# A change to a kernel

A Trainium2 kernel in Tile. Each change is traced through the code before it is run; then its result is given, and at the end why.

## The reference

~~~python
import jax, jax.numpy as jnp
from jax import lax
import numpy as np
D_MODEL = 1024
BATCH = 1
SEQ = 1024
DEPTH = 1
HEAD_DIM = 64
W_CONV = D_MODEL // 2
W_ATTN = D_MODEL - W_CONV
N_CONV_GROUPS = W_CONV // HEAD_DIM
N_ATTN_HEADS = W_ATTN // HEAD_DIM
CONV_K = 3
D_FF = 4 * D_MODEL
PLE_DIM = 256
Q_BLOCK = 128
EPS = 1e-6
IN_COLS = 3 * W_CONV + 3 * W_ATTN
kernel_name = "hymba_shortconv_stickbreaking_hybrid"
def rmsnorm(x, g):
    xf = x.astype(jnp.float32)
    y = xf * lax.rsqrt(jnp.mean(xf * xf, axis=-1, keepdims=True) + EPS)
    return (y * g.astype(jnp.float32)).astype(x.dtype)
def head_rmsnorm(y, g):
    b, s, w = y.shape
    yf = y.astype(jnp.float32).reshape(b, s, w // HEAD_DIM, HEAD_DIM)
    yf = yf * lax.rsqrt(jnp.mean(yf * yf, axis=-1, keepdims=True) + EPS)
    return (yf.reshape(b, s, w) * g.astype(jnp.float32)).astype(y.dtype)
def short_gated_conv(b_gate, c_gate, u, w_conv):
    v = c_gate * u
    y = lax.conv_general_dilated(
        v, w_conv[:, None, :].astype(v.dtype),
        window_strides=(1,), padding=[(CONV_K - 1, 0)],
        dimension_numbers=('NWC', 'WIO', 'NWC'),
        feature_group_count=v.shape[-1])
    return b_gate * y
def stick_breaking_attention(q, k, v):
    b, h, s, dh = q.shape
    n_blk = s // Q_BLOCK
    scale = dh ** -0.5
    qb = q.reshape(b, h, n_blk, Q_BLOCK, dh).transpose(2, 0, 1, 3, 4)
    kf = k.astype(jnp.float32)
    vf = v.astype(jnp.float32)
    key_pos = jnp.arange(s)
    def one_block(args):
        qi, blk = args
        z = jnp.einsum('bhqd,bhkd->bhqk', qi.astype(jnp.float32), kf) * scale
        q_pos = blk * Q_BLOCK + jnp.arange(Q_BLOCK)
        mask = key_pos[None, :] < q_pos[:, None]
        log_keep = jnp.where(mask, jax.nn.log_sigmoid(-z), 0.0)
        suffix = lax.cumsum(log_keep, axis=3, reverse=True) - log_keep
        a = jnp.where(mask, jnp.exp(jax.nn.log_sigmoid(z) + suffix), 0.0)
        return jnp.einsum('bhqk,bhkd->bhqd', a, vf)
    out = lax.map(one_block, (qb, jnp.arange(n_blk)))
    return out.transpose(1, 2, 0, 3, 4).reshape(b, h, s, dh).astype(q.dtype)
def setup_inputs(seed: int = 0) -> dict:
    key = jax.random.key(seed)
    ks = jax.random.split(key, 20)
    f32 = jnp.float32
    def nrm(k, shape, fan_in):
        return jax.random.normal(k, shape, f32) * (fan_in ** -0.5)
    def gain(k, shape):
        return 1.0 + 0.02 * jax.random.normal(k, shape, f32)
    return {
        "x": jax.random.normal(ks[0], (BATCH, SEQ, D_MODEL), f32),
        "p": jax.random.normal(ks[1], (DEPTH, BATCH, SEQ, PLE_DIM), f32),
        "g_mix": gain(ks[2], (DEPTH, D_MODEL)),
        "w_in": nrm(ks[3], (DEPTH, D_MODEL, IN_COLS), D_MODEL),
        "conv_w": nrm(ks[4], (DEPTH, CONV_K, W_CONV), CONV_K),
        "g_conv_out": gain(ks[5], (DEPTH, W_CONV)),
        "g_attn_out": gain(ks[6], (DEPTH, W_ATTN)),
        "w_out": nrm(ks[7], (DEPTH, W_CONV + W_ATTN, D_MODEL), W_CONV + W_ATTN),
        "g_mlp": gain(ks[8], (DEPTH, D_MODEL)),
        "w_up": nrm(ks[9], (DEPTH, D_MODEL, D_FF), D_MODEL),
        "w_down": nrm(ks[10], (DEPTH, D_FF, D_MODEL), D_FF),
        "g_ple": gain(ks[11], (DEPTH, D_MODEL)),
        "w_ple_gate": nrm(ks[12], (DEPTH, D_MODEL, D_MODEL), D_MODEL),
        "w_ple_proj": nrm(ks[13], (DEPTH, PLE_DIM, D_MODEL), PLE_DIM),
        "g_final": gain(ks[14], (D_MODEL,)),
    }
def reference(x, p, g_mix, w_in, conv_w, g_conv_out, g_attn_out, w_out, g_mlp, w_up, w_down,
              g_ple, w_ple_gate, w_ple_proj, g_final):
    b, s, _ = x.shape
    splits = [W_CONV, 2 * W_CONV, 3 * W_CONV, 3 * W_CONV + W_ATTN, 3 * W_CONV + 2 * W_ATTN]
    h = x
    for i in range(DEPTH):
        a = rmsnorm(h, g_mix[i])
        proj = a @ w_in[i]
        cb, cc, cu, q, k, v = jnp.split(proj, splits, axis=-1)
        conv_out = head_rmsnorm(short_gated_conv(cb, cc, cu, conv_w[i]), g_conv_out[i])
        to_heads = lambda t: t.reshape(b, s, N_ATTN_HEADS, HEAD_DIM).transpose(0, 2, 1, 3)
        attn = stick_breaking_attention(to_heads(q), to_heads(k), to_heads(v))
        attn = head_rmsnorm(attn.transpose(0, 2, 1, 3).reshape(b, s, W_ATTN), g_attn_out[i])
        h = h + jnp.concatenate([conv_out, attn], axis=-1) @ w_out[i]
        m = rmsnorm(h, g_mlp[i])
        h = h + jnp.square(jax.nn.relu(m @ w_up[i])) @ w_down[i]
        gate = jax.nn.sigmoid(rmsnorm(h, g_ple[i]) @ w_ple_gate[i])
        h = h + gate * (p[i] @ w_ple_proj[i])
    return rmsnorm(h, g_final)
_first_inputs = setup_inputs
def setup_inputs(seed=0):
    import zlib
    import numpy as np
    out = dict(_first_inputs(seed))
    spreads = {}
    factors = {'g_conv_out': 5.269, 'g_attn_out': 5.317, 'g_mlp': 4.081, 'g_ple': 8.0, 'g_final': 2.88}
    for name, (base, spread) in spreads.items():
        noise = np.random.default_rng([zlib.crc32(name.encode()), seed]).standard_normal(out[name].shape)
        drawn = base * np.exp(spread * noise) if base else spread * noise
        out[name] = __import__('jax').numpy.asarray(drawn.astype(out[name].dtype))
    for name, factor in factors.items():
        out[name] = (out[name] * factor).astype(out[name].dtype)
    return out
_narrow_inputs = setup_inputs
def setup_inputs(seed=0):
    out = dict(_narrow_inputs(seed))
    wider = {'g_conv_out': 3.87, 'g_attn_out': 3.86, 'g_ple': 12.0, 'g_final': 3.25}
    for name, times in wider.items():
        mean = out[name].mean()
        out[name] = (mean + times * (out[name] - mean)).astype(out[name].dtype)
    return out
_drawn_inputs = setup_inputs
def setup_inputs(seed=0):
    import zlib
    import numpy as np
    out = dict(_drawn_inputs(seed))
    spreads = {}
    factors = {}
    for name, (base, spread) in spreads.items():
        noise = np.random.default_rng([zlib.crc32(name.encode()), seed]).standard_normal(out[name].shape)
        drawn = base * np.exp(spread * noise) if base else spread * noise
        out[name] = __import__('jax').numpy.asarray(drawn.astype(out[name].dtype))
    for name, factor in factors.items():
        out[name] = (out[name] * factor).astype(out[name].dtype)
    return out
~~~

## The kernel

This version passes the check below.

~~~python
from collections import deque
from contextlib import ExitStack
import concourse.bass as bass
import concourse.tile as tile
from concourse import mybir
from concourse.masks import make_identity
from concourse._compat import with_exitstack
F32 = mybir.dt.float32
F32R = mybir.dt.float32r
AF = mybir.ActivationFunctionType
ALU = mybir.AluOpType
P = 128
S = 1024
D = 1024
KT = D // P
HB = 512
NH = S // HB
EPS = 1e-6
AHEAD = 1
def MULT_DVE(s0, n):
    return True
class Units:
    def __init__(self, pool, sizes):
        self.pool = pool
        self.free_q = {}
        self.n = 0
        self.count = 0
        for g, k in sizes.items():
            self.free_q[g] = deque(range(self.n, self.n + k))
            self.n += k
    def get(self, group, dtype, shape=(P, S)):
        i = self.free_q[group].popleft()
        self.count += 1
        t = self.pool.tile(list(shape), dtype, name=f"u{self.count}", tag=f"u{i}")
        return (t, i, group)
    def put(self, u, group=None):
        self.free_q[group or u[2]].append(u[1])
    def move(self, src, dst, k):
        for _ in range(k):
            self.free_q[dst].append(self.free_q[src].popleft())
def f32(ap):
    return ap.bitcast(F32)
@with_exitstack
def hybrid_layer_kernel(ctx: ExitStack, tc: tile.TileContext, x, p, g_mix, w_in, conv_w, g_conv_out,
                        g_attn_out, w_out, g_mlp, w_up, w_down, g_ple, w_ple_gate, w_ple_proj,
                        g_final, out):
    nc = tc.nc
    x, p, w_in, conv_w, w_out, w_up, w_down, w_gate, w_proj, out = (
        x[0], p[0, 0], w_in[0], conv_w[0], w_out[0], w_up[0], w_down[0], w_ple_gate[0], w_ple_proj[0], out[0])
    const = ctx.enter_context(tc.tile_pool(name="const", bufs=1))
    small = ctx.enter_context(tc.tile_pool(name="small", bufs=4))
    upool = ctx.enter_context(tc.tile_pool(name="units", bufs=1))
    psum = ctx.enter_context(tc.tile_pool(name="psum", bufs=1, space=bass.MemoryType.PSUM))
    dpool = ctx.enter_context(tc.tile_pool(name="dram", bufs=1, space=bass.MemoryType.DRAM))
    U = Units(upool, {"A": 16, "VY": 10, "QK": 9, "T": 8, "W": 5, "C": 2})
    PS_BUFS = {"mm": 2, "z": 2, "tr": 2, "av": 2}
    def bank(tag):
        return psum.tile([P, HB], F32, name="ps_" + tag, tag=tag, bufs=PS_BUFS[tag])
    ident = const.tile([P, P], F32, name="ident")
    make_identity(nc, ident)
    headmean = const.tile([P, 2], F32, name="headmean")
    nc.vector.memset(headmean, 0.0)
    nc.vector.memset(headmean[0:64, 0:1], 1.0 / 64)
    nc.vector.memset(headmean[64:128, 1:2], 1.0 / 64)
    future = const.tile([P, HB], F32, name="future")
    nc.vector.memset(future, 0.0)
    nc.vector.memset(future[:, HB - P:HB], 1.0)
    nc.gpsimd.affine_select(out=future[:, HB - P:HB], in_=future[:, HB - P:HB], pattern=[[1, P]],
                            compare_op=ALU.is_ge, fill=0.0, base=0, channel_multiplier=-1)
    mhalf = const.tile([P, 16], F32, name="mhalf")
    nc.vector.memset(mhalf, -0.5)
    G_MIX, G_MLP, G_PLE, G_CONV, G_ATTN, CW = 0, 8, 16, 24, 28, 32
    gc = const.tile([P, 44], F32, name="gc")
    def load_gains():
        rows_u = U.get("C", F32, (P, S))
        rows = rows_u[0][0:44, 0:P]
        nc.sync.dma_start(out=rows[0:8], in_=g_mix[0].rearrange("(k p) -> k p", p=P))
        nc.sync.dma_start(out=rows[8:16], in_=g_mlp[0].rearrange("(k p) -> k p", p=P))
        nc.sync.dma_start(out=rows[16:24], in_=g_ple[0].rearrange("(k p) -> k p", p=P))
        nc.sync.dma_start(out=rows[24:28], in_=g_conv_out[0].rearrange("(k p) -> k p", p=P))
        nc.sync.dma_start(out=rows[28:32], in_=g_attn_out[0].rearrange("(k p) -> k p", p=P))
        nc.sync.dma_start(out=rows[32:44], in_=conv_w.rearrange("c (k p) -> (c k) p", p=P))
        gt = bank("tr")
        nc.tensor.transpose(gt[:, 0:44], rows, ident[0:44, 0:44])
        nc.vector.tensor_copy(out=gc, in_=gt[:, 0:44])
        U.put(rows_u)
    def split(raw, hi, lo):
        nc.scalar.copy(out=hi, in_=raw)
        nc.vector.tensor_tensor(out=lo, in0=raw, in1=f32(hi), op=ALU.subtract)
    def rstd_of(src, junk):
        ms = small.tile([P, 1], F32, name="ms")
        nc.scalar.activation(junk, src, AF.Square, accum_out=ms)
        me = small.tile([P, 1], F32, name="me")
        nc.gpsimd.tensor_scalar(out=me, in0=ms, scalar1=1.0 / D, scalar2=EPS, op0=ALU.mult, op1=ALU.add)
        rs = small.tile([P, 1], F32, name="rs")
        nc.gpsimd.tensor_tensor(out=rs, in0=me, in1=mhalf[:, 0:1], op=ALU.pow)
        return rs
    def norm_rows(src, dst):
        rs = rstd_of(src, dst)
        nc.vector.tensor_scalar(out=dst, in0=src, scalar1=rs, scalar2=None, op0=ALU.mult)
    def transposed(rows, gcol, hi, lo):
        for d in range(KT):
            tp = bank("tr")
            for i in range(4):
                nc.tensor.transpose(tp[:, i * P:(i + 1) * P], rows[i][:, d * P:(d + 1) * P], ident)
            h = hi[d // 2][:, d % 2, :]
            g = gc[:, gcol + d:gcol + d + 1]
            nc.scalar.activation(h, tp, AF.Copy, scale=g)
            nc.vector.scalar_tensor_tensor(out=lo[d // 2][:, d % 2, :], in0=tp, scalar=g, in1=f32(h),
                                           op0=ALU.mult, op1=ALU.subtract)
    def act_units(group):
        hi = [U.get(group, F32R, (P, 2, HB)) for _ in range(4)]
        lo = [U.get(group, F32R, (P, 2, HB)) for _ in range(4)]
        return hi, lo
    def tiles(us):
        return [u[0] for u in us]
    def product(ps, ops):
        n = 3 * len(ops)
        i = 0
        for (lh, ll, rh, rl) in ops:
            for a, b in ((lh, rh), (lh, rl), (ll, rh)):
                nc.tensor.matmul(ps, a, b, start=(i == 0), stop=(i == n - 1))
                i += 1
    pp_d = dpool.tile([S, D], F32, name="pp_d")
    def ple_projection():
        wr = U.get("W", F32, (P, S))
        wr2 = U.get("W", F32, (P, S))
        pin = [U.get("T", F32, (P, 4, 256)) for _ in range(2)]
        for h in range(2):
            nc.sync.dma_start(out=pin[h][0], in_=p[h * HB:(h + 1) * HB].rearrange("(t p) e -> p t e", p=P))
        nc.scalar.dma_start(out=wr[0], in_=w_proj[0:P])
        nc.scalar.dma_start(out=wr2[0], in_=w_proj[P:2 * P])
        load_gains()
        wph, wpl = [], []
        for r in (wr, wr2):
            a, b = U.get("W", F32R), U.get("W" if r is wr else "QK", F32R)
            split(r[0], a[0], b[0])
            wph.append(a)
            wpl.append(b)
        ph = [U.get("QK", F32R) for _ in range(2)]
        pl = [U.get("QK", F32R) for _ in range(2)]
        for h in range(2):
            for e in range(2):
                tp = bank("tr")
                for i in range(4):
                    nc.tensor.transpose(tp[:, i * P:(i + 1) * P], pin[h][0][:, i, e * P:(e + 1) * P], ident)
                sl = slice(h * HB, (h + 1) * HB)
                nc.scalar.copy(out=ph[e][0][:, sl], in_=tp)
                nc.vector.tensor_tensor(out=pl[e][0][:, sl], in0=tp, in1=f32(ph[e][0][:, sl]), op=ALU.subtract)
        for u in pin:
            U.put(u)
        U.put(wr)
        U.put(wr2)
        yield
        for tt in range(8):
            ts_ = slice(tt * P, (tt + 1) * P)
            st = U.get("T", F32)
            for dh in range(2):
                ds_ = slice(dh * HB, (dh + 1) * HB)
                ps = bank("mm")
                product(ps, [(ph[e][0][:, ts_], pl[e][0][:, ts_], wph[e][0][:, ds_], wpl[e][0][:, ds_])
                             for e in range(2)])
                nc.scalar.copy(out=st[0][:, ds_], in_=ps)
            nc.sync.dma_start(out=pp_d[ts_], in_=st[0])
            U.put(st)
            yield
        for u in wph + wpl + ph + pl:
            U.put(u)
    ple = ple_projection()
    next(ple)
    aTh, aTl = [], []
    for h in range(NH):
        a, b = act_units("A")
        aTh.append(a)
        aTl.append(b)
    xs = []
    for i in range(8):
        xt = U.get("VY", F32)
        nc.sync.dma_start(out=xt[0], in_=x[i * P:(i + 1) * P])
        xs.append(xt)
    wv_raw = []
    for k in range(4):
        r = U.get("QK", F32, (P, 2, HB))
        nc.sync.dma_start(out=r[0], in_=w_in[k * 256:(k + 1) * 256, 2560:3072].rearrange("(t p) c -> p t c", p=P))
        wv_raw.append(r)
    def norm_half_x(h):
        rows = []
        for i in range(4):
            xn = xs[4 * h + i]
            jk = U.get("C", F32)
            rs = rstd_of(xn[0], jk[0])
            U.put(jk)
            nc.vector.tensor_scalar(out=xn[0], in0=xn[0], scalar1=rs, scalar2=None, op0=ALU.mult)
            rows.append(xn[0])
        transposed(rows, G_MIX, tiles(aTh[h]), tiles(aTl[h]))
    norm_half_x(0)
    for _ in range(4):
        next(ple, None)
    norm_half_x(1)
    for _ in range(5):
        next(ple, None)
    for u in xs:
        U.put(u)
    def aT(h, d, part):
        src = (aTh if part == 0 else aTl)[h]
        return src[d // 2][0][:, d % 2, :]
    wvh, wvl = [], []
    for k in range(4):
        a, b = U.get("T", F32R, (P, 2, HB)), U.get("W", F32R, (P, 2, HB))
        split(wv_raw[k][0], a[0], b[0])
        wvh.append(a)
        wvl.append(b)
        U.put(wv_raw[k])
    V = [[U.get("VY", F32R, (P, 4, 2, P)) for _ in range(2)] for _ in range(4)]
    for st in range(8):
        h, off = st // 4, (st % 4) * P
        ps = bank("mm")
        product(ps, [(aT(h, d, 0)[:, off:off + P], aT(h, d, 1)[:, off:off + P],
                      wvh[d // 2][0][:, d % 2, :], wvl[d // 2][0][:, d % 2, :]) for d in range(KT)])
        for pr in range(4):
            vt = V[pr][st // 4][0][:, st % 4].rearrange("p a (b c) -> p (a b) c", c=64)
            src = ps[:, pr * P:(pr + 1) * P].rearrange("p (a c) -> p a c", c=64)
            hi, lo = vt[:, 0:4:3, :], vt[:, 1:3, :]
            nc.scalar.copy(out=hi, in_=src)
            nc.vector.tensor_tensor(out=lo, in0=src, in1=f32(hi), op=ALU.subtract)
    for u in wvh + wvl:
        U.put(u)
    def load_cols(w, col, group="W"):
        r = U.get(group, F32, (P, KT, P))
        nc.sync.dma_start(out=r[0], in_=w[:, col:col + P].rearrange("(t p) c -> p t c", p=P))
        return r
    def split_cols(r, group="W"):
        hi, lo = U.get(group, F32R, (P, KT, P)), U.get(group, F32R, (P, KT, P))
        split(r[0], hi[0], lo[0])
        U.put(r)
        return hi, lo
    def proj_bank(w2, h, tag="mm", act=None):
        ps = bank(tag)
        get = act or aT
        product(ps, [(w2[0][0][:, d, :], w2[1][0][:, d, :], get(h, d, 0), get(h, d, 1)) for d in range(KT)])
        return ps
    class Stream:
        def __init__(self, cols, w):
            self.cols, self.w = deque(cols), w
            self.raw, self.ready = deque(), deque()
            self._load()
            self._split()
        def _load(self):
            if self.cols:
                self.raw.append(load_cols(self.w, self.cols.popleft()))
        def _split(self):
            if self.raw:
                self.ready.append(split_cols(self.raw.popleft()))
                self._load()
        def next(self):
            self._split()
            return self.ready.popleft()
        def done(self, w2):
            for u in w2:
                U.put(u)
    qcols = lambda pr: [1536 + pr * P, 2048 + pr * P]
    ccols = lambda j: [512 + j * P, 1024 + j * P, j * P]
    order = []
    for pr in range(4):
        if pr == 0:
            order += qcols(0)
        order += ccols(pr)
        if pr < 3:
            order += qcols(pr + 1)
    stream = Stream(order, w_in)
    QK = {}
    def qk_projection(pr):
        w2 = stream.next()
        Q = [U.get("QK", F32R) for _ in range(2)]
        K = [[U.get("QK", F32R) for _ in range(2)] for _ in range(2)]
        QK[pr] = (Q, K)
        for h in range(NH):
            ps = proj_bank(w2, h)
            sl = slice(h * HB, (h + 1) * HB)
            for hd in range(2):
                src = ps[hd * 64:hd * 64 + 64]
                hi = Q[hd][0][hd * 64:hd * 64 + 64, sl]
                lo = Q[hd][0][64 - hd * 64:128 - hd * 64, sl]
                nc.scalar.activation(hi, src, AF.Copy, scale=0.125)
                nc.vector.scalar_tensor_tensor(out=lo, in0=src, scalar=0.125, in1=f32(hi),
                                               op0=ALU.mult, op1=ALU.subtract)
            yield
        stream.done(w2)
        w2 = stream.next()
        for h in range(NH):
            ps = proj_bank(w2, h)
            sl = slice(h * HB, (h + 1) * HB)
            for hd in range(2):
                src = ps[hd * 64:hd * 64 + 64]
                own = slice(hd * 64, hd * 64 + 64)
                oth = slice(64 - hd * 64, 128 - hd * 64)
                K1, K2 = K[hd][0][0], K[hd][1][0]
                nc.scalar.copy(out=K1[own, sl], in_=src)
                nc.scalar.copy(out=K1[oth, sl], in_=src)
                nc.vector.tensor_tensor(out=K2[own, sl], in0=src, in1=f32(K1[own, sl]), op=ALU.subtract)
                nc.vector.tensor_tensor(out=K2[oth, sl], in0=src, in1=f32(K1[own, sl]), op=ALU.subtract)
            yield
        stream.done(w2)
    Y = {}
    def head_norm(y, gcol):
        sq = U.get("C", F32)
        nc.scalar.activation(sq[0], y, AF.Square)
        st = bank("tr")
        for t in range(8):
            nc.tensor.matmul(st[:, 2 * t:2 * t + 2], sq[0][:, t * P:(t + 1) * P], headmean, start=True, stop=True)
        ms = small.tile([P, 16], F32, name="hms")
        nc.vector.tensor_scalar(out=ms, in0=st[:, 0:16], scalar1=EPS, scalar2=None, op0=ALU.add)
        rs = small.tile([P, 16], F32, name="hrs")
        nc.gpsimd.tensor_tensor(out=rs, in0=ms, in1=mhalf, op=ALU.pow)
        nc.vector.tensor_copy(out=sq[0].rearrange("p (a b) -> p a b", b=64),
                              in_=rs.unsqueeze(2).broadcast_to([P, 16, 64]))
        for h in range(NH):
            r = bank("tr")
            for t in range(4):
                nc.tensor.transpose(r[:, t * P:(t + 1) * P], sq[0][:, (4 * h + t) * P:(4 * h + t + 1) * P], ident)
            sl = slice(h * HB, (h + 1) * HB)
            nc.vector.scalar_tensor_tensor(out=y[:, sl], in0=y[:, sl], scalar=gc[:, gcol:gcol + 1], in1=r,
                                           op0=ALU.mult, op1=ALU.mult)
        U.put(sq)
    def conv_tile(j):
        y = U.get("VY", F32)
        Y[j] = y
        cv = U.get("C", F32)
        v = cv[0]
        w2 = stream.next()
        for h in range(NH):
            ps = proj_bank(w2, h)
            nc.scalar.copy(out=v[:, h * HB:(h + 1) * HB], in_=ps)
            yield
        stream.done(w2)
        w2 = stream.next()
        for h in range(NH):
            sl = slice(h * HB, (h + 1) * HB)
            ps = proj_bank(w2, h)
            nc.vector.tensor_tensor(out=v[:, sl], in0=ps, in1=v[:, sl], op=ALU.mult)
            yield
        stream.done(w2)
        tap = lambda k: gc[:, CW + 4 * k + j:CW + 4 * k + j + 1]
        nc.gpsimd.tensor_scalar(out=y[0], in0=v, scalar1=tap(2), scalar2=1.0, op0=ALU.mult, op1=ALU.mult)
        nc.vector.scalar_tensor_tensor(out=y[0][:, 1:], in0=v[:, :S - 1], scalar=tap(1), in1=y[0][:, 1:],
                                       op0=ALU.mult, op1=ALU.add)
        nc.vector.scalar_tensor_tensor(out=y[0][:, 2:], in0=v[:, :S - 2], scalar=tap(0), in1=y[0][:, 2:],
                                       op0=ALU.mult, op1=ALU.add)
        U.put(cv)
        w2 = stream.next()
        for h in range(NH):
            sl = slice(h * HB, (h + 1) * HB)
            ps = proj_bank(w2, h)
            nc.vector.tensor_tensor(out=y[0][:, sl], in0=ps, in1=y[0][:, sl], op=ALU.mult)
            yield
        stream.done(w2)
        head_norm(y[0], G_CONV + j)
    def attend_front(pr, hd, c):
        Q, K = QK[pr]
        q, k1, k2 = Q[hd][0], K[hd][0][0], K[hd][1][0]
        both = c < 2
        if both:
            ku, bu = U.get("T", F32), U.get("T", F32)
        views, units = [], []
        for i, tb in enumerate((2 * c, 2 * c + 1)):
            n = P * (tb + 1)
            if both:
                keep, beta = ku[0][:, i * HB:i * HB + n], bu[0][:, i * HB:i * HB + n]
            else:
                ku, bu = U.get("T", F32), U.get("T", F32)
                keep, beta = ku[0][:, 0:n], bu[0][:, 0:n]
            for s0 in ((HB, 0) if n > HB else (0,)):
                s1 = min(s0 + HB, n)
                z = bank("z")
                for j, k in enumerate((k1, k2)):
                    nc.tensor.matmul(z[:, :s1 - s0], q[:, tb * P:(tb + 1) * P], k[:, s0:s1],
                                     start=(j == 0), stop=(j == 1))
                nc.scalar.activation(keep[:, s0:s1], z[:, :s1 - s0], AF.Sigmoid, scale=-1.0)
                nc.scalar.activation(beta[:, s0:s1], z[:, :s1 - s0], AF.Sigmoid)
                rev = keep[:, s0:s1][:, ::-1]
                if s1 == n:
                    w = s1 - s0
                    dg = beta[:, n - P:n]
                    nc.gpsimd.affine_select(out=dg, in_=dg, pattern=[[-1, P]], compare_op=ALU.is_gt, fill=0.0,
                                            base=0, channel_multiplier=1)
                    nc.vector.tensor_tensor_scan(out=rev, data0=rev, data1=future[:, HB - w:HB][:, ::-1],
                                                 initial=1.0, op0=ALU.mult, op1=ALU.max)
                    e = n - 1
                else:
                    nc.vector.tensor_tensor_scan(out=rev, data0=rev, data1=rev, initial=keep[:, s1:s1 + 1],
                                                 op0=ALU.mult, op1=ALU.bypass)
                    e = s1
                (nc.vector if MULT_DVE(s0, n) else nc.gpsimd).tensor_tensor(
                    out=beta[:, s0:e], in0=beta[:, s0:e], in1=keep[:, s0 + 1:e + 1], op=ALU.mult)
            views.append(beta)
            if not both:
                U.put(ku)
                units.append(bu)
        if both:
            U.put(ku)
            units.append(bu)
        return views, units
    def attend_back(pr, hd, c, a):
        y = Y[4 + pr][0]
        av = bank("av")[:, 0:256]
        n = 2 * c + 2
        for jp in range(c + 1):
            tp = bank("tr")
            diag = jp == c
            blocks = [(2 * jp, 0), (2 * jp, 1)] + ([] if diag else [(2 * jp + 1, 0)]) + [(2 * jp + 1, 1)]
            for i, (j, t) in enumerate(blocks):
                nc.tensor.transpose(tp[:, i * P:(i + 1) * P], a[0][t][:, j * P:(j + 1) * P], ident)
            w = len(blocks) * P
            aT2 = U.get("T", F32R, (P, 2, HB))
            ah, al = aT2[0][:, 0, :], aT2[0][:, 1, :]
            nc.scalar.copy(out=ah[:, :w], in_=tp[:, :w])
            nc.vector.tensor_tensor(out=al[:, :w], in0=tp[:, :w], in1=f32(ah[:, :w]), op=ALU.subtract)
            for jj in range(2):
                j = 2 * jp + jj
                v = V[pr][j // 4][0][:, j % 4, hd, :]
                t0 = P if (diag and jj) else 0
                c0 = 256 * jj
                for part in (ah, al):
                    nc.tensor.matmul(av[:, t0:256], v, part[:, c0:c0 + 256 - t0],
                                     start=(j == 0 and part is ah), stop=(j == n - 1 and part is al))
            U.put(aT2)
        for u in a[1]:
            U.put(u)
        own = slice(hd * 64, hd * 64 + 64)
        oth = slice(64 - hd * 64, 128 - hd * 64)
        tmp = small.tile([P, 256], F32, name="avt", bufs=1)
        nc.scalar.copy(out=tmp[own], in_=av[oth])
        nc.vector.tensor_tensor(out=y[own, c * 256:(c + 1) * 256], in0=av[own], in1=tmp[own], op=ALU.add)
    def attention(pr):
        Y[4 + pr] = U.get("VY", F32)
        todo = deque()
        Q, K = QK[pr]
        for hd in range(2):
            for c in range(4):
                todo.append((hd, c, attend_front(pr, hd, c)))
                if len(todo) > AHEAD:
                    attend_back(pr, *todo.popleft())
                if c == 3:
                    U.put(Q[hd])
                    for u in K[hd]:
                        U.put(u)
                yield c + 1
        while todo:
            attend_back(pr, *todo.popleft())
        head_norm(Y[4 + pr][0], G_ATTN + pr)
        for u in V[pr]:
            U.put(u)
        yield 1
    for _ in qk_projection(0):
        pass
    def run(pr, *gens):
        fill = (step for g in gens for step in g())
        n_fill = {0: 10, 1: 10, 2: 10, 3: 14}[pr]
        done, acc = 0, 0.0
        for w in attention(pr):
            acc += w * n_fill / 21.0
            while done < int(acc):
                next(fill, None)
                done += 1
        for _ in fill:
            pass
    h1 = []
    def load_rows(w, f, group):
        r = U.get(group, F32)
        nc.sync.dma_start(out=r[0], in_=w[f * P:(f + 1) * P])
        return r
    def split_unit(r, group):
        a, b = U.get(group, F32R), U.get(group, F32R)
        split(r[0], a[0], b[0])
        U.put(r)
        return a, b
    def out_bank(fs, y2, w2, tt, dh):
        ts_, ds_ = slice(tt * P, (tt + 1) * P), slice(dh * HB, (dh + 1) * HB)
        ps = bank("mm")
        product(ps, [(y2[f][0][0][:, ts_], y2[f][1][0][:, ts_], w2[f][0][0][:, ds_], w2[f][1][0][:, ds_])
                     for f in range(fs)])
        nc.vector.tensor_tensor(out=h1[tt][0][:, ds_], in0=ps, in1=h1[tt][0][:, ds_], op=ALU.add)
    def out_conv():
        for h in range(NH):
            for u in aTh[h] + aTl[h]:
                U.put(u)
        y2, w2 = [], []
        for f in range(4):
            w2.append(split_unit(load_rows(w_out, f, "W"), "A"))
            y2.append(split_unit(Y[f], "A"))
        for tt in range(8):
            u = U.get(["VY", "VY", "VY", "VY", "QK", "QK", "QK", "W"][tt], F32)
            nc.sync.dma_start(out=u[0], in_=x[tt * P:(tt + 1) * P])
            h1.append(u)
            for dh in range(2):
                out_bank(4, y2, w2, tt, dh)
            yield
        for a, b in y2 + w2:
            U.put(a)
            U.put(b)
    run(0, lambda: conv_tile(0), lambda: qk_projection(1))
    run(1, lambda: conv_tile(1), lambda: qk_projection(2))
    run(2, lambda: conv_tile(2), lambda: qk_projection(3))
    run(3, lambda: conv_tile(3), out_conv)
    U.move("T", "W", 7)
    U.move("C", "W", 2)
    U.move("QK", "W", 6)
    def load_half(w, k, dh):
        r = U.get("W", F32, (P, 2, HB))
        nc.sync.dma_start(out=r[0], in_=w[k * 256:(k + 1) * 256, dh * HB:(dh + 1) * HB]
                          .rearrange("(t p) c -> p t c", p=P))
        return r
    def split_half(r):
        a, b = U.get("W", F32R, (P, 2, HB)), U.get("W", F32R, (P, 2, HB))
        split(r[0], a[0], b[0])
        U.put(r)
        return a, b
    mTh, mTl = [None, None], [None, None]
    def norm_half(h, src, gcol, group, tmp):
        hi, lo = act_units(group)
        rows = [U.get(tmp, F32) for _ in range(4)]
        for i in range(4):
            norm_rows(src[4 * h + i][0], rows[i][0])
        transposed([r[0] for r in rows], gcol, tiles(hi), tiles(lo))
        for r in rows:
            U.put(r)
        return hi, lo
    y2, w2 = [], []
    for f in range(4):
        w2.append(split_unit(load_rows(w_out, 4 + f, "W"), "A"))
        y2.append(split_unit(Y[4 + f], "W"))
    for tt in range(8):
        for dh in range(2):
            out_bank(4, y2, w2, tt, dh)
        if tt == 3:
            mTh[0], mTl[0] = norm_half(0, h1, G_MLP, "A", "W")
    for a, b in y2 + w2:
        U.put(a)
        U.put(b)
    mTh[1], mTl[1] = norm_half(1, h1, G_MLP, "A", "W")
    U.move("VY", "W", len(U.free_q["VY"]))
    U.move("QK", "W", len(U.free_q["QK"]))
    def mT(h, d, part):
        src = (mTh if part == 0 else mTl)[h]
        return src[d // 2][0][:, d % 2, :]
    G = 2
    NG = 32 // G
    def load_up(g):
        r = [U.get("W", F32, (P, 4, 256)) for _ in range(2)]
        for k in range(2):
            nc.sync.dma_start(out=r[k][0], in_=w_up[k * HB:(k + 1) * HB, g * 256:(g + 1) * 256]
                              .rearrange("(t p) c -> p t c", p=P))
        return r
    def split_up(r):
        res = []
        for k in range(2):
            a, b = U.get("W", F32R, (P, 4, 256)), U.get("W", F32R, (P, 4, 256))
            split(r[k][0], a[0], b[0])
            U.put(r[k])
            res.append((a, b))
        return res
    def up(g, w2):
        hid = []
        for f in range(G):
            hid.append((U.get("W", F32R), U.get("W", F32R)))
        for h in range(NH):
            sl = slice(h * HB, (h + 1) * HB)
            for f in range(G):
                fs = slice(f * P, (f + 1) * P)
                ps = bank("mm")
                product(ps, [(w2[d // 4][0][0][:, d % 4, fs], w2[d // 4][1][0][:, d % 4, fs],
                              mT(h, d, 0), mT(h, d, 1)) for d in range(KT)])
                r = U.get("W", F32)
                rr, s2 = r[0][:, 0:HB], r[0][:, HB:2 * HB]
                hi, lo = hid[f][0][0][:, sl], hid[f][1][0][:, sl]
                nc.scalar.activation(rr, ps, AF.Relu)
                nc.scalar.activation(hi, rr, AF.Square)
                nc.vector.tensor_tensor(out=s2, in0=rr, in1=rr, op=ALU.mult)
                nc.vector.tensor_tensor(out=lo, in0=s2, in1=f32(hi), op=ALU.subtract)
                U.put(r)
        for a, b in w2:
            U.put(a)
            U.put(b)
        return hid
    def load_down(g):
        r = []
        for f in range(G):
            u = U.get("W", F32)
            nc.sync.dma_start(out=u[0], in_=w_down[(g * G + f) * P:(g * G + f + 1) * P])
            a, b = U.get("W", F32R), U.get("W", F32R)
            split(u[0], a[0], b[0])
            U.put(u)
            r.append((a, b))
        return r
    dtags = ["z", "tr", "av"]
    dcount = [0]
    def down(hid, w2, after=None):
        for tt in range(8):
            ts_ = slice(tt * P, (tt + 1) * P)
            for dh in range(2):
                ds_ = slice(dh * HB, (dh + 1) * HB)
                ps = bank(dtags[dcount[0] % 3])
                dcount[0] += 1
                product(ps, [(hid[f][0][0][:, ts_], hid[f][1][0][:, ts_], w2[f][0][0][:, ds_], w2[f][1][0][:, ds_])
                             for f in range(G)])
                nc.vector.tensor_tensor(out=h1[tt][0][:, ds_], in0=ps, in1=h1[tt][0][:, ds_], op=ALU.add)
            if after:
                after(tt)
        for a, b in list(hid) + list(w2):
            U.put(a)
            U.put(b)
    wu = split_up(load_up(0))
    hid_prev = None
    wd_prev = None
    for g in range(NG):
        raw = load_up(g + 1) if g + 1 < NG else None
        wd = load_down(g)
        hid = up(g, wu)
        if raw:
            wu = split_up(raw)
        if hid_prev:
            down(hid_prev, wd_prev)
        hid_prev, wd_prev = hid, wd
    nTh, nTl = [None, None], [None, None]
    def after(tt):
        if tt == 3:
            nTh[0], nTl[0] = norm_half(0, h1, G_PLE, "A", "W")
    U.put_mT = [u for hh in range(2) for u in mTh[hh] + mTl[hh]]
    for u in U.put_mT:
        U.put(u, "W" if u in mTh[0] + mTl[0] else None)
    wg = []
    for dh in range(2):
        wg.append([split_half(load_half(w_gate, k, dh)) for k in range(4)])
        if dh == 0:
            down(hid_prev, wd_prev, after)
    nTh[1], nTl[1] = norm_half(1, h1, G_PLE, "W", "W")
    gf = U.get("W", F32)
    nc.sync.dma_start(out=gf[0], in_=g_final.partition_broadcast(P))
    for tt in range(8):
        h, off = tt // 4, (tt % 4) * P
        pp = U.get("W", F32)
        nc.sync.dma_start(out=pp[0], in_=pp_d[tt * P:(tt + 1) * P])
        for dh in range(2):
            ds_ = slice(dh * HB, (dh + 1) * HB)
            ps = bank("mm")
            product(ps, [(nTh[h][d // 2][0][:, d % 2, off:off + P], nTl[h][d // 2][0][:, d % 2, off:off + P],
                          wg[dh][d // 2][0][0][:, d % 2, :], wg[dh][d // 2][1][0][:, d % 2, :])
                         for d in range(KT)])
            sg = U.get("W", F32)
            nc.scalar.activation(sg[0][:, 0:HB], ps, AF.Sigmoid)
            nc.vector.tensor_tensor(out=sg[0][:, HB:2 * HB], in0=sg[0][:, 0:HB], in1=pp[0][:, ds_], op=ALU.mult)
            nc.vector.tensor_tensor(out=h1[tt][0][:, ds_], in0=sg[0][:, HB:2 * HB], in1=h1[tt][0][:, ds_], op=ALU.add)
            U.put(sg)
        rs = rstd_of(h1[tt][0], pp[0])
        nc.vector.scalar_tensor_tensor(out=h1[tt][0], in0=h1[tt][0], scalar=rs, in1=gf[0],
                                       op0=ALU.mult, op1=ALU.mult)
        nc.sync.dma_start(out=out[tt * P:(tt + 1) * P], in_=h1[tt][0])
        U.put(pp)
_INS = ['x', 'p', 'g_mix', 'w_in', 'conv_w', 'g_conv_out', 'g_attn_out', 'w_out', 'g_mlp', 'w_up', 'w_down',
        'g_ple', 'w_ple_gate', 'w_ple_proj', 'g_final']
def kernel(**inputs):
    import numpy as _np
    import concourse.bacc as _bacc
    from concourse.bass_utils import run_bass_kernel_spmd as _run
    nc = _bacc.Bacc("TRN2", target_bir_lowering=False, num_devices=1)
    arrays, args = {}, []
    for name in _INS:
        a = _np.ascontiguousarray(inputs[name])
        arrays[f"in_{name}"] = a
        args.append(nc.dram_tensor(f"in_{name}", a.shape, mybir.dt.from_np(a.dtype), kind="ExternalInput").ap())
    args.append(nc.dram_tensor("out_h", (1, S, D), F32, kind="ExternalOutput").ap())
    with tile.TileContext(nc, schedule_with_timeline_sim=True) as tc:
        hybrid_layer_kernel(tc, *args)
    r = _run(nc, [arrays], core_ids=[0])
    return r.results[0]["out_h"]
~~~

## The check

Each version is built for the chip and then run in the instruction-level simulator with its race detector on. The run must end, and the outputs must be finite and agree with the reference within bounds. A version can fail by a data race, a semaphore race, a deadlock, NaN or inf, wrong values, a read of memory that it has not written, or a refusal by the build. The simulator fills memory that was never written with NaN and refuses most reads of bytes that still belong to an earlier tile. Tile gives a tile its slot at its first write; tiles of one tag take their slots in the order in which the code first writes them, while other ready work may be reordered; a deadlock over slots is found when the kernel is built. The race detector takes semaphore waits and drains, with what follows from them, as order. Queue order serves between TensorE's matmuls and transposes, except in the row-tile case below; on another engine it does not order a compute instruction's write after an earlier compute instruction's read, whatever the distance. It also counts as data races, when nothing orders them, two engines on one PSUM bank and 32-partition quadrant, reads included; two matmuls from different row tiles of one tiling mode into one bank and quadrant; and two Pool instructions in which different Q7 cores both read or both write the same 16 partitions, the cores being counted from each operand's start partition. A wait on an engine's compute instruction covers its earlier compute instructions. Most reads of SBUF or PSUM bytes last written under another tensor's name are refused, padding included.

## Change 1, to the kernel above

~~~diff
--- before.py
+++ after.py
@@ -16,9 +16,8 @@
 HB = 512
 NH = S // HB
 EPS = 1e-6
-AHEAD = 1
-def MULT_DVE(s0, n):
-    return True
+LAG = 2
+QUOTA = 10.0
 class Units:
     def __init__(self, pool, sizes):
         self.pool = pool
@@ -114,13 +113,17 @@
         return hi, lo
     def tiles(us):
         return [u[0] for u in us]
-    def product(ps, ops):
+    def product_steps(ps, ops):
         n = 3 * len(ops)
         i = 0
         for (lh, ll, rh, rl) in ops:
             for a, b in ((lh, rh), (lh, rl), (ll, rh)):
                 nc.tensor.matmul(ps, a, b, start=(i == 0), stop=(i == n - 1))
                 i += 1
+            yield 3
+    def product(ps, ops):
+        for _ in product_steps(ps, ops):
+            pass
     pp_d = dpool.tile([S, D], F32, name="pp_d")
     def ple_projection():
         wr = U.get("W", F32, (P, S))
@@ -234,11 +237,9 @@
         split(r[0], hi[0], lo[0])
         U.put(r)
         return hi, lo
-    def proj_bank(w2, h, tag="mm", act=None):
-        ps = bank(tag)
-        get = act or aT
-        product(ps, [(w2[0][0][:, d, :], w2[1][0][:, d, :], get(h, d, 0), get(h, d, 1)) for d in range(KT)])
-        return ps
+    def proj_bank(ps, w2, h):
+        yield from product_steps(ps, [(w2[0][0][:, d, :], w2[1][0][:, d, :], aT(h, d, 0), aT(h, d, 1))
+                                      for d in range(KT)])
     class Stream:
         def __init__(self, cols, w):
             self.cols, self.w = deque(cols), w
@@ -269,13 +270,18 @@
             order += qcols(pr + 1)
     stream = Stream(order, w_in)
     QK = {}
+    qk_ready = set()
+    normed = set()
     def qk_projection(pr):
+        while len(U.free_q["QK"]) < 6:
+            yield 0
         w2 = stream.next()
         Q = [U.get("QK", F32R) for _ in range(2)]
         K = [[U.get("QK", F32R) for _ in range(2)] for _ in range(2)]
         QK[pr] = (Q, K)
         for h in range(NH):
-            ps = proj_bank(w2, h)
+            ps = bank("mm")
+            yield from proj_bank(ps, w2, h)
             sl = slice(h * HB, (h + 1) * HB)
             for hd in range(2):
                 src = ps[hd * 64:hd * 64 + 64]
@@ -284,11 +290,11 @@
                 nc.scalar.activation(hi, src, AF.Copy, scale=0.125)
                 nc.vector.scalar_tensor_tensor(out=lo, in0=src, scalar=0.125, in1=f32(hi),
                                                op0=ALU.mult, op1=ALU.subtract)
-            yield
         stream.done(w2)
         w2 = stream.next()
         for h in range(NH):
-            ps = proj_bank(w2, h)
+            ps = bank("mm")
+            yield from proj_bank(ps, w2, h)
             sl = slice(h * HB, (h + 1) * HB)
             for hd in range(2):
                 src = ps[hd * 64:hd * 64 + 64]
@@ -299,12 +305,13 @@
                 nc.scalar.copy(out=K1[oth, sl], in_=src)
                 nc.vector.tensor_tensor(out=K2[own, sl], in0=src, in1=f32(K1[own, sl]), op=ALU.subtract)
                 nc.vector.tensor_tensor(out=K2[oth, sl], in0=src, in1=f32(K1[own, sl]), op=ALU.subtract)
-            yield
         stream.done(w2)
+        qk_ready.add(pr)
     Y = {}
-    def head_norm(y, gcol):
+    def head_norm(y, gcol, which):
         sq = U.get("C", F32)
         nc.scalar.activation(sq[0], y, AF.Square)
+        yield 2
         st = bank("tr")
         for t in range(8):
             nc.tensor.matmul(st[:, 2 * t:2 * t + 2], sq[0][:, t * P:(t + 1) * P], headmean, start=True, stop=True)
@@ -314,6 +321,7 @@
         nc.gpsimd.tensor_tensor(out=rs, in0=ms, in1=mhalf, op=ALU.pow)
         nc.vector.tensor_copy(out=sq[0].rearrange("p (a b) -> p a b", b=64),
                               in_=rs.unsqueeze(2).broadcast_to([P, 16, 64]))
+        yield 2
         for h in range(NH):
             r = bank("tr")
             for t in range(4):
@@ -321,25 +329,30 @@
             sl = slice(h * HB, (h + 1) * HB)
             nc.vector.scalar_tensor_tensor(out=y[:, sl], in0=y[:, sl], scalar=gc[:, gcol:gcol + 1], in1=r,
                                            op0=ALU.mult, op1=ALU.mult)
+            if h == 0:
+                yield 1
         U.put(sq)
+        normed.add(which)
     def conv_tile(j):
-        y = U.get("VY", F32)
-        Y[j] = y
         cv = U.get("C", F32)
         v = cv[0]
         w2 = stream.next()
         for h in range(NH):
-            ps = proj_bank(w2, h)
+            ps = bank("mm")
+            yield from proj_bank(ps, w2, h)
             nc.scalar.copy(out=v[:, h * HB:(h + 1) * HB], in_=ps)
-            yield
         stream.done(w2)
         w2 = stream.next()
         for h in range(NH):
             sl = slice(h * HB, (h + 1) * HB)
-            ps = proj_bank(w2, h)
+            ps = bank("mm")
+            yield from proj_bank(ps, w2, h)
             nc.vector.tensor_tensor(out=v[:, sl], in0=ps, in1=v[:, sl], op=ALU.mult)
-            yield
         stream.done(w2)
+        while not U.free_q["VY"]:
+            yield 0
+        y = U.get("VY", F32)
+        Y[j] = y
         tap = lambda k: gc[:, CW + 4 * k + j:CW + 4 * k + j + 1]
         nc.gpsimd.tensor_scalar(out=y[0], in0=v, scalar1=tap(2), scalar2=1.0, op0=ALU.mult, op1=ALU.mult)
         nc.vector.scalar_tensor_tensor(out=y[0][:, 1:], in0=v[:, :S - 1], scalar=tap(1), in1=y[0][:, 1:],
@@ -350,11 +363,23 @@
         w2 = stream.next()
         for h in range(NH):
             sl = slice(h * HB, (h + 1) * HB)
-            ps = proj_bank(w2, h)
+            ps = bank("mm")
+            yield from proj_bank(ps, w2, h)
             nc.vector.tensor_tensor(out=y[0][:, sl], in0=ps, in1=y[0][:, sl], op=ALU.mult)
-            yield
         stream.done(w2)
-        head_norm(y[0], G_CONV + j)
+        defer(head_norm(y[0], G_CONV + j, j))
+    slot = [0]
+    deferred = []
+    def defer(g):
+        deferred.append([slot[0] + next(g), g])
+    def run_deferred(everything=False):
+        for d in list(deferred):
+            while d in deferred and (everything or d[0] <= slot[0]):
+                due = next(d[1], None)
+                if due is None:
+                    deferred.remove(d)
+                else:
+                    d[0] = slot[0] + due
     def attend_front(pr, hd, c):
         Q, K = QK[pr]
         q, k1, k2 = Q[hd][0], K[hd][0][0], K[hd][1][0]
@@ -369,6 +394,9 @@
             else:
                 ku, bu = U.get("T", F32), U.get("T", F32)
                 keep, beta = ku[0][:, 0:n], bu[0][:, 0:n]
+            views.append(beta)
+            if i == 1 or not both:
+                units.append(bu)
             for s0 in ((HB, 0) if n > HB else (0,)):
                 s1 = min(s0 + HB, n)
                 z = bank("z")
@@ -390,80 +418,89 @@
                     nc.vector.tensor_tensor_scan(out=rev, data0=rev, data1=rev, initial=keep[:, s1:s1 + 1],
                                                  op0=ALU.mult, op1=ALU.bypass)
                     e = s1
-                (nc.vector if MULT_DVE(s0, n) else nc.gpsimd).tensor_tensor(
+                (nc.vector if s0 > 0 else nc.gpsimd).tensor_tensor(
                     out=beta[:, s0:e], in0=beta[:, s0:e], in1=keep[:, s0 + 1:e + 1], op=ALU.mult)
-            views.append(beta)
-            if not both:
-                U.put(ku)
-                units.append(bu)
-        if both:
-            U.put(ku)
-            units.append(bu)
-        return views, units
-    def attend_back(pr, hd, c, a):
-        y = Y[4 + pr][0]
-        av = bank("av")[:, 0:256]
+                if s0 == 0 and (i == 1 or not both):
+                    U.put(ku)
+                yield views, units
+    def back_transposes(ch, jp):
+        c, views = ch["c"], ch["views"]
+        tp = bank("tr")
+        diag = jp == c
+        blocks = [(2 * jp, 0), (2 * jp, 1)] + ([] if diag else [(2 * jp + 1, 0)]) + [(2 * jp + 1, 1)]
+        for i, (j, t) in enumerate(blocks):
+            nc.tensor.transpose(tp[:, i * P:(i + 1) * P], views[t][:, j * P:(j + 1) * P], ident)
+        w = len(blocks) * P
+        aT2 = U.get("T", F32R, (P, 2, HB))
+        ah, al = aT2[0][:, 0, :], aT2[0][:, 1, :]
+        nc.scalar.copy(out=ah[:, :w], in_=tp[:, :w])
+        nc.vector.tensor_tensor(out=al[:, :w], in0=tp[:, :w], in1=f32(ah[:, :w]), op=ALU.subtract)
+        if diag:
+            for u in ch["units"]:
+                U.put(u)
+        return aT2
+    def back_values(ch, jp, aT2):
+        pr, hd, c = ch["pr"], ch["hd"], ch["c"]
+        ah, al = aT2[0][:, 0, :], aT2[0][:, 1, :]
+        diag = jp == c
         n = 2 * c + 2
-        for jp in range(c + 1):
-            tp = bank("tr")
-            diag = jp == c
-            blocks = [(2 * jp, 0), (2 * jp, 1)] + ([] if diag else [(2 * jp + 1, 0)]) + [(2 * jp + 1, 1)]
-            for i, (j, t) in enumerate(blocks):
-                nc.tensor.transpose(tp[:, i * P:(i + 1) * P], a[0][t][:, j * P:(j + 1) * P], ident)
-            w = len(blocks) * P
-            aT2 = U.get("T", F32R, (P, 2, HB))
-            ah, al = aT2[0][:, 0, :], aT2[0][:, 1, :]
-            nc.scalar.copy(out=ah[:, :w], in_=tp[:, :w])
-            nc.vector.tensor_tensor(out=al[:, :w], in0=tp[:, :w], in1=f32(ah[:, :w]), op=ALU.subtract)
-            for jj in range(2):
-                j = 2 * jp + jj
-                v = V[pr][j // 4][0][:, j % 4, hd, :]
-                t0 = P if (diag and jj) else 0
-                c0 = 256 * jj
-                for part in (ah, al):
-                    nc.tensor.matmul(av[:, t0:256], v, part[:, c0:c0 + 256 - t0],
-                                     start=(j == 0 and part is ah), stop=(j == n - 1 and part is al))
-            U.put(aT2)
-        for u in a[1]:
-            U.put(u)
-        own = slice(hd * 64, hd * 64 + 64)
-        oth = slice(64 - hd * 64, 128 - hd * 64)
-        tmp = small.tile([P, 256], F32, name="avt", bufs=1)
-        nc.scalar.copy(out=tmp[own], in_=av[oth])
-        nc.vector.tensor_tensor(out=y[own, c * 256:(c + 1) * 256], in0=av[own], in1=tmp[own], op=ALU.add)
-    def attention(pr):
-        Y[4 + pr] = U.get("VY", F32)
-        todo = deque()
-        Q, K = QK[pr]
-        for hd in range(2):
-            for c in range(4):
-                todo.append((hd, c, attend_front(pr, hd, c)))
-                if len(todo) > AHEAD:
-                    attend_back(pr, *todo.popleft())
-                if c == 3:
+        if jp == 0:
+            ch["av"] = bank("av")[:, 0:256]
+            if hd == 0 and c == 0:
+                Y[4 + pr] = U.get("VY", F32)
+        av = ch["av"]
+        for jj in range(2):
+            j = 2 * jp + jj
+            v = V[pr][j // 4][0][:, j % 4, hd, :]
+            t0 = P if (diag and jj) else 0
+            c0 = 256 * jj
+            for part in (ah, al):
+                nc.tensor.matmul(av[:, t0:256], v, part[:, c0:c0 + 256 - t0],
+                                 start=(j == 0 and part is ah), stop=(j == n - 1 and part is al))
+        U.put(aT2)
+        if diag:
+            y = Y[4 + pr][0]
+            own = slice(hd * 64, hd * 64 + 64)
+            oth = slice(64 - hd * 64, 128 - hd * 64)
+            tmp = small.tile([P, 256], F32, name="avt", bufs=1)
+            nc.scalar.copy(out=tmp[own], in_=av[oth])
+            nc.vector.tensor_tensor(out=y[own, c * 256:(c + 1) * 256], in0=av[own], in1=tmp[own], op=ALU.add)
+            if hd == 1 and c == 3:
+                for u in V[pr]:
+                    U.put(u)
+                defer(head_norm(y, G_ATTN + pr, 4 + pr))
+    backq = deque()
+    pend = deque()
+    def attention_slots():
+        def fronts():
+            for pr in range(4):
+                while pr not in qk_ready:
+                    yield -1
+                for hd in range(2):
+                    for c in range(4):
+                        ch = {"pr": pr, "hd": hd, "c": c}
+                        for views, units in attend_front(pr, hd, c):
+                            ch["views"], ch["units"] = views, units
+                            yield pr
+                        for jp in range(c + 1):
+                            backq.append((slot[0] + LAG, ch, jp))
+                    Q, K = QK[pr]
                     U.put(Q[hd])
                     for u in K[hd]:
                         U.put(u)
-                yield c + 1
-        while todo:
-            attend_back(pr, *todo.popleft())
-        head_norm(Y[4 + pr][0], G_ATTN + pr)
-        for u in V[pr]:
-            U.put(u)
-        yield 1
-    for _ in qk_projection(0):
-        pass
-    def run(pr, *gens):
-        fill = (step for g in gens for step in g())
-        n_fill = {0: 10, 1: 10, 2: 10, 3: 14}[pr]
-        done, acc = 0, 0.0
-        for w in attention(pr):
-            acc += w * n_fill / 21.0
-            while done < int(acc):
-                next(fill, None)
-                done += 1
-        for _ in fill:
-            pass
+        fr = fronts()
+        live = True
+        while live or backq or pend:
+            slot[0] += 1
+            if pend:
+                back_values(*pend.popleft())
+            if backq and backq[0][0] <= slot[0]:
+                _, ch, jp = backq.popleft()
+                pend.append((ch, jp, back_transposes(ch, jp)))
+            run_deferred()
+            if live and len(U.free_q["T"]) >= 3:
+                live = next(fr, None) is not None
+            yield
     h1 = []
     def load_rows(w, f, group):
         r = U.get(group, F32)
@@ -477,7 +514,7 @@
     def out_bank(fs, y2, w2, tt, dh):
         ts_, ds_ = slice(tt * P, (tt + 1) * P), slice(dh * HB, (dh + 1) * HB)
         ps = bank("mm")
-        product(ps, [(y2[f][0][0][:, ts_], y2[f][1][0][:, ts_], w2[f][0][0][:, ds_], w2[f][1][0][:, ds_])
+        yield from product_steps(ps, [(y2[f][0][0][:, ts_], y2[f][1][0][:, ts_], w2[f][0][0][:, ds_], w2[f][1][0][:, ds_])
                      for f in range(fs)])
         nc.vector.tensor_tensor(out=h1[tt][0][:, ds_], in0=ps, in1=h1[tt][0][:, ds_], op=ALU.add)
     def out_conv():
@@ -487,21 +524,41 @@
         y2, w2 = [], []
         for f in range(4):
             w2.append(split_unit(load_rows(w_out, f, "W"), "A"))
+            while f not in normed:
+                yield 0
             y2.append(split_unit(Y[f], "A"))
         for tt in range(8):
             u = U.get(["VY", "VY", "VY", "VY", "QK", "QK", "QK", "W"][tt], F32)
             nc.sync.dma_start(out=u[0], in_=x[tt * P:(tt + 1) * P])
             h1.append(u)
             for dh in range(2):
-                out_bank(4, y2, w2, tt, dh)
-            yield
+                yield from out_bank(4, y2, w2, tt, dh)
         for a, b in y2 + w2:
             U.put(a)
             U.put(b)
-    run(0, lambda: conv_tile(0), lambda: qk_projection(1))
-    run(1, lambda: conv_tile(1), lambda: qk_projection(2))
-    run(2, lambda: conv_tile(2), lambda: qk_projection(3))
-    run(3, lambda: conv_tile(3), out_conv)
+    def fillers():
+        for pr in range(4):
+            yield from conv_tile(pr)
+            if pr < 3:
+                yield from qk_projection(pr + 1)
+        yield from out_conv()
+    with tc.manual_schedule(engines={mybir.EngineType.PE}):
+        for _ in qk_projection(0):
+            pass
+        fill = fillers()
+        credit = 0.0
+        for _ in attention_slots():
+            credit += QUOTA
+            while credit > 0:
+                n = next(fill, None)
+                if not n:
+                    credit = min(credit, 0)
+                    break
+                credit -= n
+        for n in fill:
+            slot[0] += 0.2 * (n or 3) / QUOTA
+            run_deferred()
+        run_deferred(True)
     U.move("T", "W", 7)
     U.move("C", "W", 2)
     U.move("QK", "W", 6)
@@ -531,7 +588,8 @@
         y2.append(split_unit(Y[4 + f], "W"))
     for tt in range(8):
         for dh in range(2):
-            out_bank(4, y2, w2, tt, dh)
+            for _ in out_bank(4, y2, w2, tt, dh):
+                pass
         if tt == 3:
             mTh[0], mTl[0] = norm_half(0, h1, G_MLP, "A", "W")
     for a, b in y2 + w2:
~~~

### Trace

**Step 1. The diff in order.**
- Constants: `AHEAD` and `MULT_DVE` go; `LAG = 2` and `QUOTA = 10.0` arrive.
- `product` becomes a wrapper over the generator `product_steps`, which yields 3 after each three matmuls. `proj_bank` and `out_bank` are generators now.
- `qk_projection` waits for 6 free QK units and sets `qk_ready`.
- `head_norm` is cut into steps, is run through `defer`, and holds a C unit across them. It sets `normed`.
- `conv_tile` takes its VY unit late, after a wait.
- `attend_front` yields per chunk. Chunks with `s0 == 0` multiply on Pool.
- `attend_back` splits into `back_transposes` (tag tr, a T unit) and `back_values` (tag av, a VY unit for Y).
- `attention_slots`, `fillers` and a `manual_schedule` on PE replace `run`.
- The later `out_bank` call is drained by a loop.

**Step 2. Are all matmuls still emitted?** `product` exhausts the generator. `start=(i == 0)` and `stop=(i == n - 1)` keep their counter across yields. The late call uses `for _ in out_bank(...): pass`, so its add into h1 is emitted. `proj_bank` is always under `yield from`, with evacuation after it. The mm bank stays open while tr, z and av matmuls are interleaved. Those are other tags, hence other banks, and the Trainium skill limits a start's clearing to its own 2 KiB bank. Nothing is lost.

**Step 3. PSUM lifetimes.** Filler products are sequential, so one mm accumulation is open at a time. `ch["av"] = bank("av")[:, 0:256]` is taken at jp 0 and read at diag. `backq` and `pend` are FIFO, so two av groups are never open together. A tr tile is filled and read within one step, in `head_norm` too: `st` is read into `ms` before `yield 2`, and each `r` is read before `yield 1`. Every old tile's uses precede the third tile's first write in code.

**Step 4. T units, 8 in all.** All 8 are free at entry, since `pin`, `st` and `wvh`, the four T parts, are returned. A front call takes at most two, only if `len(U.free_q["T"]) >= 3`, leaving at least 1. In the next slot `back_values` returns one if pending, then `back_transposes` takes one: 1 to 0 at worst, and 0 to 1 to 0 while pend is occupied. Can a front stall with nothing to drain? One c=3 front holds at most bu, ku and bu, leaving 5. A finished front not yet pushed holds 2, leaving 6. So the gate opens. If backq is not empty, backs advance without the gate and diag returns beta.

**Step 5. Is ku or beta returned too early?** For c=1, ku goes back at i=1, s0=0, after the Pool multiply. For c=3, tb=7, s0 runs 512 then 0, and the put comes at 0. Chunk 0 reads `keep[:, 1:513]`, whose element 512 was written by the first chunk. `views` and `units` are the same list objects throughout, and `backq.append` happens only after the front is exhausted, so both views are present. Beta goes back only at diag, after its transposes were emitted. For c=0 the blocks are (0,0), (0,1), (1,1), all inside the written 128 and 256 columns.

**Step 6. QK units, 9.** `qk_projection(0)` takes 6. `qk_projection(1)` needs 6 free: 3 plus 3 after head 0's fronts. The wait yields 0, which breaks the credit loop, and the fronts go on. Fronts for pr=1 yield -1, which is not None, so `live` stays true. By tt=4 of `out_conv`, pair 2's fronts have returned their units, because `conv_tile(3)` waited for V[2]. Three are free for h1, and finally 9-3 = 6 match `U.move("QK", "W", 6)`.

**Step 7. VY units, 10.** V holds 8; Y[4] and Y[0] take the other two. Could `conv_tile(1)` starve `Y[4 + pr] = U.get("VY", F32)` for pr=1, which has no wait? V[0] returns two units at pair 0's last diag, FIFO before pair 1's first value step. The conv takes one and Y[5] the other. `conv_tile(2)` follows `qk_projection(2)`, which needs pair 1's head 0 fronts, 12 slots. Y[5] is taken at about slot 6 or 7 of them. In `out_conv`, Y[0..3] give four back before h1 takes four, so Y[7]'s unit remains.

**Step 8. C units, 2.** Holders are cv, a conv norm and an attention norm. A norm lasts 2+2+1 = 5 slots. A conv norm and the next cv are separated by 96 matmuls, over 9 slots at QUOTA 10. Pair 1, from slot t: cv t to about t+10, attention norm about t+10 to t+15, conv norm from about t+14. The peak is 2. After conv 3 there is no cv, so norms 3 and 7 make at most 2. `popleft` never meets an empty queue.

**Step 9. W and A.** `stream.next` reaches 5 W as before, and filler order keeps `done` ahead of the next call. `out_conv` frees 16 A after the last product that reads aT, then uses 8+8.

**Step 10. Norm ordering.** The y of a pair is complete at hd=1, c=3 before `defer`. `while f not in normed` guards the split of Y[f]. After attention ends, `slot[0] += 0.2 * (n or 3) / QUOTA` rises even on n=0, so this wait ends. `run_deferred(True)` finishes norms 4 to 7 before `split_unit(Y[4 + f], "W")`. Removal iterates over a copy and no defer occurs inside. T and C are fully back for the moves of 7 and 2.

**Step 11. New Pool multiply.** `beta` and `keep` are fp32 in SBUF on partitions 0 to 127, legal for Pool. It follows the Pool `affine_select` on the same beta; both start at partition 0, so each Q7 core keeps its own 16 partitions. Stale same-engine data and the write by ACT into a reused ku are tracked tile accesses, which receive waits. The DVE scan to Pool edge is tracked too. Values are the same product.

**Step 12. Fixed PE order.** Can it close a cycle? Every data, slot and PE edge goes forward in the emitted code, by steps 3 to 10: each unit's last use comes before its put, and its put before the next get. Code order is therefore a valid execution. The body of `manual_schedule` is not printed, so its acceptance stays a residual risk.

**Step 13. Weighing.** No fault was found. The riskiest new access is the ungated VY get for Y[4+pr], closed by V[pr]'s puts at `hd == 1 and c == 3`, ahead in FIFO. Next is the Pool multiply on beta, closed by tracked waits and equal start partitions. The forecast is a pass.

Verdict before the run: it passes the check (chance of passing: 84 in 100).

### Result

The version passed the check.

## Why change 1 passed

A near version gave wrong values:

~~~text
output 0 (1, 1024, 1024): relative error 3.277e-01 (under 2e-2 is asked for); farthest at (0, 116, 949): -0.33465489745140076 for 5.14674711227417
~~~

From that version to this one:

~~~diff
--- before.py
+++ after.py
@@ -272,4 +272,5 @@
     QK = {}
     qk_ready = set()
+    normed = set()
     def qk_projection(pr):
         while len(U.free_q["QK"]) < 6:
@@ -308,5 +309,5 @@
         qk_ready.add(pr)
     Y = {}
-    def head_norm(y, gcol):
+    def head_norm(y, gcol, which):
         sq = U.get("C", F32)
         nc.scalar.activation(sq[0], y, AF.Square)
@@ -332,4 +333,5 @@
                 yield 1
         U.put(sq)
+        normed.add(which)
     def conv_tile(j):
         cv = U.get("C", F32)
@@ -366,5 +368,5 @@
             nc.vector.tensor_tensor(out=y[0][:, sl], in0=ps, in1=y[0][:, sl], op=ALU.mult)
         stream.done(w2)
-        defer(head_norm(y[0], G_CONV + j))
+        defer(head_norm(y[0], G_CONV + j, j))
     slot = [0]
     deferred = []
@@ -467,5 +469,5 @@
                 for u in V[pr]:
                     U.put(u)
-                defer(head_norm(y, G_ATTN + pr))
+                defer(head_norm(y, G_ATTN + pr, 4 + pr))
     backq = deque()
     pend = deque()
@@ -523,4 +525,6 @@
         for f in range(4):
             w2.append(split_unit(load_rows(w_out, f, "W"), "A"))
+            while f not in normed:
+                yield 0
             y2.append(split_unit(Y[f], "A"))
         for tt in range(8):
@@ -553,5 +557,5 @@
                 credit -= n
         for n in fill:
-            slot[0] += 0.2 * n / QUOTA
+            slot[0] += 0.2 * (n or 3) / QUOTA
             run_deferred()
         run_deferred(True)
~~~

The place most easily broken is the last conv norm. `defer(head_norm(y[0], G_CONV + j, j))` emits only the Square at once; the statistics and the scaling of y come when `run_deferred` meets its slot. `out_conv` follows directly in `fillers`, so for f = 3 nothing but a gate stands between the deferred scaling and `y2.append(split_unit(Y[f], "A"))`. Tile orders accesses as the code writes them, so a split emitted first would read the unscaled y, and `split_unit` would also hand its unit back.

`while f not in normed: yield 0` keeps it right: `normed.add(which)` stands after both halves were scaled. The yielded 0 breaks the credit loop, slots advance, and the norm comes due. In the drain loop `(n or 3)` advances `slot[0]` on a 0 as well.

The near version lacks the gate, and its message, finite values with relative error 3.277e-01, fits an un-normalised conv tile entering the w_out product. The message names no tensor, but the code does: without the gate nothing yields between the `defer` of conv norm 3 and `split_unit(Y[3], "A")`, so Y[3] is split unscaled. Norms 4 to 7 need no gate: `run_deferred(True)` comes before their split. The deciding rule comes from the code: emission order defines the value read.

On a chip. No chip run of this version is shown, and a pass in the simulator leaves that open.

The trace in hindsight. The forecast was right. Step 10 decided it by quoting `while f not in normed`, though step 13 ranked the VY get and the Pool multiply as riskier.
Step 4 holds: `len(U.free_q["T"]) >= 3` minus two leaves at least 1, so with `pend` empty the count goes 1 to 0 at worst, and in the next slot the put comes before the get, 0 to 1 to 0. Step 13 names the wrong puts: V[pr]'s puts come after the get for Y[4+pr], whose unit, for pr 1 to 3, comes from the previous pair's V, as step 7 has it for pr=1.
Step 12 rested on the unprinted body of `manual_schedule`; the pass settles that the build accepts it here. Steps 7 and 8 rested on approximate slot counts; the pass settles that no queue was empty at a `popleft`.

To carry over. When a change turns an in-place normalisation into deferred generator steps, check that every later reader of that tile is emitted only after the last step, and that the waiting loop still advances the clock that makes the step due.
